# A change to a kernel

A Trainium2 kernel in raw Bass. Each change is traced through the code before it is run; then its result is given, and at the end why.

## The inputs

From the reference program:

~~~python
D_MODEL = 1024
BATCH = 1
SEQ = 1024
DEPTH = 1
DEC_BATCH = 8
DEC_SEQ = 4
PAST_LEN = 8192
PAGE_SIZE = 128
D_RG = D_MODEL
RG_BLOCKS = 8
RG_BLOCK_W = D_RG // RG_BLOCKS
RG_C = 8.0
CONV_W = 4
D_SSD = D_MODEL
SSD_HEAD_DIM = 64
SSD_HEADS = D_SSD // SSD_HEAD_DIM
SSD_GROUPS = 2
SSD_STATE = 128
SSD_CHUNK = 128
D_SSD_CONV = D_SSD + 2 * SSD_GROUPS * SSD_STATE
D_XA = D_MODEL
MEM_HEADS = 4
MEM_HEAD_DIM = D_XA // MEM_HEADS
N_MEM = 256
D_MIX = D_RG + D_SSD + D_XA
IN_SIZES = (D_RG, D_RG, D_SSD_CONV, D_SSD, SSD_HEADS, D_XA, D_XA)
D_IN = sum(IN_SIZES)
DEEPNORM_ALPHA = (2 * DEPTH) ** 0.25
DEEPNORM_BETA = (8 * DEPTH) ** -0.25
LN_EPS = 1e-5
RMS_EPS = 1e-5
kernel_name = 'hymba_style_rglru_ssd_memxattn_step'
~~~

The reference program's inputs, by name, type and shape:

~~~text
x_prompt: float32 [1, 1024, 1024]
x_sample: float32 [8, 4, 1024]
mem_prompt: float32 [1, 256, 1024]
state_rg_conv: float32 [1, 8, 3, 1024]
state_rg_h: float32 [1, 8, 1024]
state_ssd_conv: float32 [1, 8, 3, 1536]
state_ssd_h: float32 [1, 8, 16, 64, 128]
cache_mem_k: float32 [1, 8, 256, 4, 256]
cache_mem_v: float32 [1, 8, 256, 4, 256]
w_in: float32 [1, 1024, 6672]
rg_conv_w: float32 [1, 4, 1024]
rg_conv_b: float32 [1, 1024]
w_rg_a: float32 [1, 8, 128, 128]
b_rg_a: float32 [1, 1024]
w_rg_i: float32 [1, 8, 128, 128]
b_rg_i: float32 [1, 1024]
rg_lambda: float32 [1, 1024]
ssd_conv_w: float32 [1, 4, 1536]
ssd_conv_b: float32 [1, 1536]
ssd_dt_bias: float32 [1, 16]
ssd_a_log: float32 [1, 16]
ssd_d: float32 [1, 16]
ssd_norm_g: float32 [1, 1024]
w_mem_k: float32 [1, 1024, 1024]
w_mem_v: float32 [1, 1024, 1024]
w_out: float32 [1, 3072, 1024]
ln_g: float32 [1, 1024]
ln_b: float32 [1, 1024]
~~~

## The kernel

This version passes the check below. Parts that the changes do not touch are left out, as marked.

~~~python
from contextlib import ExitStack
import concourse.bass as bass
from concourse import mybir
import numpy as np
F32 = mybir.dt.float32
F32R = mybir.dt.float32r
ALU = mybir.AluOpType
ACT = mybir.ActivationFunctionType
AX = mybir.AxisListType
P = 128
D = 1024
NT = D // P
SEQ, NB, DS = 1024, 8, 4
ST = NB * DS
T = SEQ + ST
CW = T // 3
LP = SEQ - 2 * CW
K1 = 3
PADW = K1 + SEQ + NB * (K1 + DS)
CV = PADW - K1
XBC = 12
NG, HG, HD, NS = 2, 8, 64, 128
NH = NG * HG
Q = 128
NC = SEQ // Q
MH, MD, NM = 4, 256, 256
NTT = (T + P - 1) // P
ALPHA = 2.0 ** 0.25
EPS = 1e-5
UNIT = 1024
RAW, SLOTS = 3, 5
D_BCAST, D_TURN = 10, 13
STEPS = 2 * NC + NG
AHEAD = SLOTS - 1
PARTS = 4
U_RG = 0
U_ORG = U_RG + 2 * NT
U_XBC = U_ORG + 8
U_Z = U_XBC + XBC
U_OSSD = U_Z + NT
U_WK = U_OSSD + 8
U_WV = U_WK + NT
U_Q = U_WV + 8
U_XG = U_Q + NT
U_OXA = U_XG + NT
UNITS = U_OXA + 8
J_RG = 0
J_DT = J_RG + 2 * NT
J_XBC = J_DT + 1
J_Z = J_XBC + XBC
J_Q = J_Z + NT
J_XG = J_Q + NT
IN_SHAPES = dict(
# ... lines 54 to 59 left out
OUT_SHAPES = dict(
# ... lines 61 to 64 left out
    def __init__(self, eng, sem):
        self.eng, self.sem, self.n = eng, sem, 0
    def did(self, ins):
        ins.then_inc(self.sem, 1)
        self.n += 1
    def settle(self):
        self.eng.wait_ge(self.sem, self.n)
def sample(ap):
    return ap[:, SEQ:T].rearrange("p (b i) -> p b i", i=DS)
def padded_samples(ap):
    return ap[:, K1 + SEQ:PADW].rearrange("p (b j) -> p b j", j=K1 + DS)
def hybrid_step(nc, A, O):
    with ExitStack() as top:
        sem_names = {}
        def sem(name):
            s = top.enter_context(nc.semaphore(name))
            sem_names[name] = s
            return s
        def sb(stack, name, shape, dt=F32):
            return stack.enter_context(nc.sbuf_tensor(name, shape, dt))
# ... lines 85 to 92 left out
        bank = top.enter_context(nc.psum_tensor("bank", [P, 8, 512], F32))
        scratch = nc.dram_tensor("partial", [T, D], F32, kind="Internal").ap()
# ... lines 95 to 156 left out
        with ExitStack() as cs:
# ... lines 158 to 163 left out
            k_h = sb(cs, "k_h", [P, D])
            k_L = sb(cs, "k_L", [P, 2, HG, Q])
            k_EA = sb(cs, "k_EA", [P, 4, Q])
            k_xs = sb(cs, "k_xs", [P, 2, HG, HD])
            k_xd = sb(cs, "k_xd", [P, 2, HG, HD])
            k_bt = sb(cs, "k_bt", [P, 2, Q])
            e_EA = sb(cs, "e_EA", [P, NG, 4, ST])
            e_bt = sb(cs, "e_bt", [ST, NG, NS])
            e_bm = sb(cs, "e_bm", [ST, 2, NS])
            e_y = sb(cs, "e_y", [P, 4, DS])
        e_h = wraw[:, 0:2, :]
        e_xd = wraw[0:ST, 2, :].rearrange("p (g h d) -> p g h d", g=NG, h=HG)
        cg.close()
        with ExitStack() as cx:
# ... lines 178 to 227 left out
        k_y, k_st = sem("k_y"), sem("k_st")
        k_exp, k_ea = sem("k_exp"), sem("k_ea")
        k_zero, k_xt, k_m, k_yd, k_hd = sem("k_zero"), sem("k_xt"), sem("k_m"), sem("k_yd"), sem("k_hd")
        k_dec, k_hm = sem("k_dec"), sem("k_hm")
        e_b, e_hm = sem("e_b"), sem("e_hm")
        e_st, e_hd = sem("e_st"), sem("e_hd")
        hs_in = [sem(f"hs_in{i}") for i in range(2)]
        hs_out = [sem(f"hs_out{i}") for i in range(2)]
# ... lines 236 to 264 left out
        def split_ready(n):
            if n in lo_by_dve:
                return lo_dve, n - lo_by_dve[0] + 1
            return lo_done, n + 1 - (len(lo_by_dve) if n >= U_Q else 0)
        def enter_after(eng, name):
            eng.wait_ge(phase_done, 3 * phases[name])
        def end_phase(eng, name):
            eng.drain().then_inc(phase_done, 1)
            enter_after(eng, name)
        def part_source(n):
            s, half, tt = n // (2 * NTT), n % (2 * NTT) // NTT, n % NTT
            rows = slice(tt * P, min(T, tt * P + P))
            cols = slice(0, D) if s == 2 and half else slice(512 * half, 512 * half + 512)
            return (A["x_tok"] if s == 0 else scratch)[rows, cols]
        def step_decays(e):
            L = k_L[:, e % 2]
            return L if e >= 2 else L[0:ST].rearrange("p h i -> p (h i)")[:, 0:HG * ST].rearrange("p (h i) -> p h i", h=HG)
        def step_shape(e):
            return (ST, NC) if e < 2 else (Q, (e - 2) // 2)
        block = top.enter_context(nc.Block())
        @block.sync
        def _(sp):
            def load_units(a, b):
                for n in range(a, b):
                    if n >= RAW:
                        sp.wait_ge(*split_ready(n - RAW))
                    sp.dma_start(wraw[:, n % RAW, :], A["w_stream"][n]).then_inc(unit_landed[n % RAW], 16)
# ... lines 292 to 317 left out
            def load_state(b):
                sp.dma_start(e_h[:, b % 2, :], A["h0T"][b]).then_inc(hs_in[b % 2], 16)
            def store_state(b):
                sp.wait_ge(e_hd, NG * (b + 1))
                sp.dma_start(O["h_sample"][b], e_h[:, b % 2, :]).then_inc(hs_out[b % 2], 16)
            load_state(0)
# ... lines 324 to 329 left out
            store_state(NB - 1)
            sp.wait_ge(k_hd, 2 * NC)
            sp.dma_start(O["h_prompt"], k_h[:]).then_inc(stored, 16)
            for i in range(2):
# ... lines 334 to 342 left out
            def load_cache(n):
                if n >= 2:
                    sp.wait_ge(b_used, n - 1)
                src = A["cache_k"][n] if n < NB else A["cache_v"][n - NB]
                sp.dma_start(b_kv[:, n % 2, :], src.rearrange("p a c -> p (a c)")).then_inc(b_in[n % 2], 16)
# ... lines 348 to 358 left out
        def _(pool):
            def lo_units(a, b):
                for n in range(a, b):
                    pool.wait_ge(hi_done, n + 1)
                    nc.gpsimd.tensor_tensor(wlo[:, n % SLOTS, :], wraw[:, n % RAW, :],
                                            whi[:, n % SLOTS, :].bitcast(F32), ALU.subtract).then_inc(lo_done, 1)
            lo_units(0, U_Z + AHEAD)
            gtt = nc.gpsimd.tensor_tensor
            def decayed_x(e):
                q, tt = step_shape(e)
                g = e % 2
                pool.wait_ge(k_xt, e + 1)
                if e >= 4:
                    pool.wait_ge(k_st, e - 3)
                gtt(k_xd[:, g] if e >= 2 else e_xd[:, g], k_xs[0:q, g],
                    s_tok[0:q, tt, 32 + HG * g:32 + HG * g + HG].unsqueeze(2).to_broadcast([q, HG, HD]),
                    ALU.mult).then_inc(k_dec, 1)
            def decay_state(h, col, g, done):
                hv = h.rearrange("p (h d) -> p h d", h=HG)
                gtt(hv, hv, s_dec[:, col, HG * g:HG * g + HG].unsqueeze(2).to_broadcast([P, HG, HD]),
                    ALU.mult).then_inc(done, 1)
            def decay_prompt_state(e):
                g = e % 2
                pool.wait_ge(k_y, e + 1)
                pool.wait_ge(*((k_hd, e - 3) if e >= 4 else (k_zero, 1)))
                decay_state(k_h[:, 512 * g:512 * g + 512], (e - 2) // 2, g, k_hm)
            pool.wait_ge(*split_ready(U_Z + AHEAD - 1))
            for e in range(STEPS):
                if e >= 2:
                    b, g = (e - 2) // 2, e % 2
                    if e >= 4:
                        pool.wait_ge(e_st, e - 3)
                    gtt(e_bm[:, e % 2, :], e_bt[:, g, :], s_bat[:, b:b + 1].to_broadcast([ST, NS]),
                        ALU.mult).then_inc(e_b, 1)
                    pool.wait_ge(k_turned, e + 1)
                    pool.wait_ge(hs_in[b % 2], 16 * (b // 2 + 1))
# ... lines 395 to 418 left out
        def _(pe):
            mm = nc.tensor.matmul
            def split_product(out, lh, ll, rh, rl, first, last):
                mm(out, lh, rh, start=first, stop=False)
                mm(out, lh, rl, start=False, stop=False)
                return mm(out, ll, rh, start=False, stop=last)
            def project(j, wh, wl, m, bank_free):
                for c in range(3):
                    bank_free(c)
                    for k in range(NT):
                        if j == J_RG and c == 0:
                            pe.wait_ge(x_lo, k + 1)
                        cols = slice(CW * c, CW * c + CW)
                        last = split_product(bank[0:m, 3 * (j % 2) + c, 0:CW], wh[:, k * m:(k + 1) * m],
                                             wl[:, k * m:(k + 1) * m], xh[:, k, cols], xl[:, k, cols],
                                             k == 0, k == NT - 1)
                    last.then_inc(proj_ready, 1)
            def project_unit(j, n, bank_free):
                pe.wait_ge(*split_ready(n))
                project(j, whi[:, n % SLOTS, :], wlo[:, n % SLOTS, :], P, bank_free)
            def project_all(j, n, tiles, freed, before):
                for k in range(tiles):
                    def bank_free(c):
                        if k >= 2:
                            pe.wait_ge(freed, before + 3 * (k - 2) + c + 1)
                    project_unit(j + k, n + k, bank_free)
            def out_project(s, base, after_step=lambda n: None):
                banks = out_banks[s]
                def products(n, j, last_pair):
                    half, tt = n // NTT % 2, n % NTT
                    m = min(P, T - tt * P)
                    if tt == 0:
                        pe.wait_ge(*split_ready(base + 4 * half + j))
                    for k in (2 * j, 2 * j + 1):
                        u = (base + 4 * half + j) % SLOTS
                        wc = slice((k % 2) * 512, (k % 2) * 512 + 512)
                        bk = banks[n % len(banks)]
                        o = bank[0:m, bk[k // 4] if s == 1 else bk, :]
                        last = split_product(o, o_mh[:, n % 2, k, 0:m], o_ml[:, n % 2, k, 0:m], whi[:, u, wc],
                                             wlo[:, u, wc], k in ((0, 4) if s == 1 else (0,)),
                                             k in ((3, 7) if s == 1 else (7,)))
                    return last
                for n in range(2 * NTT * s, 2 * NTT * (s + 1)):
                    tt = n % NTT
                    def begin(n):
                        pe.wait_ge(mix_lo, n + 1)
                        if n >= len(banks):
                            pe.wait_ge(out_added, n - len(banks) + 1)
                    if tt < NTT - 2:
                        begin(n)
                        for j in range(4):
                            last = products(n, j, False)
                        last.then_inc(out_ready, 1)
                    elif tt == NTT - 2:
                        begin(n)
                        begin(n + 1)
                        for j in range(4):
                            last = products(n, j, True)
                            if j == 3:
                                last.then_inc(out_ready, 1)
                            last = products(n + 1, j, True)
                            last.then_inc(out_ready if j == 3 else out_unit, 1)
                    after_step(n)
            for i in range(NT):
                def x_bank_free(c):
                    if i:
                        pe.wait_ge(proj_evac, 3 * (i - 1) + c + 1)
                def g_bank_free(c):
                    if i:
                        pe.wait_ge(gate_used, 3 * (i - 1) + c + 1)
                project_unit(J_RG + 2 * i, U_RG + 2 * i, x_bank_free)
                project_unit(J_RG + 2 * i + 1, U_RG + 2 * i + 1, g_bank_free)
                pe.wait_ge(rg_conv, i + 1)
                pe.wait_ge(rw_in[i % 2], 16 * (i // 2 + 1))
                for c in range(3):
                    cols = slice(K1 + c * (CV // 3), K1 + (c + 1) * (CV // 3))
                    for w in range(2):
                        if 3 * i + c:
                            pe.wait_ge(rg_tanh, 2 * (3 * i + c) - 1 + w)
                        mm(bank[:, 6 + w, 0:CV // 3], r_w[:, i % 2, w * P:(w + 1) * P], r_u[:, cols],
                           start=True, stop=True).then_inc(rg_gates, 1)
            pe.wait_ge(d_lo, 1)
            pe.wait_ge(proj_evac, 3 * NT)
            project(J_DT, d_wh, d_wl, NH, lambda c: None)
            end_phase(pe, "R")
            def ssd_prelude(n):
                if n == D_BCAST:
                    pe.wait_ge(d_diag, 1)
                    mm(bank[:, 7, 0:16 * NH], d_ones, d_lw[:, 0:16 * NH],
                       start=True, stop=True).then_inc(d_bcast, 1)
                if n == D_TURN:
                    pe.wait_ge(d_decay, 1)
                    pe.wait_ge(d_free, 1)
                    for k in range(NTT):
                        m = min(P, T - k * P)
                        last = nc.tensor.transpose(bank[0:m, 7, k * 48:(k + 1) * 48], d_ts[:, k * P:k * P + m],
                                                   ident[0:48, 0:48])
                    last.then_inc(d_turned, 1)
            out_project(0, U_ORG, ssd_prelude)
            end_phase(pe, "O0")
            project_all(J_XBC, U_XBC, XBC, proj_evac, 3 * (NT + 1))
            end_phase(pe, "C")
            def before_scan(e):
                q, tt = step_shape(e)
                g = e % 2
                tk = slice(tt * P, tt * P + q)
                mask = s_maskr if e >= 2 else s_smaskr
                if e:
                    pe.wait_ge(k_m, e)
                for t in range(4):
                    nc.tensor.transpose(bank[0:q, 0, t * P:(t + 1) * P], mix[:, 4 * g + t, tk], ident[:])
                nc.tensor.transpose(bank[0:q, 1, 0:P], bc[:, g, tk], ident[:])
                last = mm(bank[0:q, 1, P:P + q], bc[:, g, tk], bc[:, 2 + g, tk], start=True, stop=True)
                if e >= 2:
                    b = (e - 2) // 2
                    pe.wait_ge(hs_in[b % 2], 16 * (b // 2 + 1))
                    for t in range(4):
                        last = mm(bank[:, 1, 2 * P + t * DS:2 * P + (t + 1) * DS],
                                  e_h[:, b % 2, 512 * g + t * P:512 * g + (t + 1) * P],
                                  bc[:, 2 + g, SEQ + DS * b:SEQ + DS * (b + 1)], start=True, stop=True)
                last.then_inc(k_turned, 1)
                if e >= 2:
                    pe.wait_ge(e_b, e - 1)
                    if e >= 4:
                        pe.wait_ge(k_hd, e - 3)
                    mm(bank[:, 6, :], e_bm[:, e % 2, :], e_xd[:, g].rearrange("p h d -> p (h d)"),
                       start=True, stop=True).then_inc(e_st, 1)
                if e:
                    pe.wait_ge(k_exp, e)
                banks = 1 if q < Q else 2
                hn = HG // banks
                for b in range(banks):
                    h0 = HG * g + hn * b
                    o = bank[0:q, 2 + b, 0:hn * q]
                    for h in range(hn):
                        mm(bank[0:q, 2 + b, h * q:(h + 1) * q], s_sel[:, h0 + h, 0:1].to_broadcast([48, q]),
                           s_acs[:, tk], start=(h == 0), stop=False, skip_group_check=True)
                    mm(o, s_acs[:, tk], s_nsel[:, h0:h0 + hn].unsqueeze(2).to_broadcast([48, hn, q]),
                       start=False, stop=False, skip_group_check=True)
                    last = mm(o, identr[0:q, 0:q], mask[0:q, 0:q].unsqueeze(1).to_broadcast([q, hn, q]),
                              start=False, stop=True, skip_group_check=True)
                last.then_inc(k_seg, 1)
                if e:
                    pe.wait_ge(k_ea, e)
                for t in range(4):
                    h = HG * g + 2 * t
                    last = mm(bank[:, 7, t * q:(t + 1) * q], s_sel[:, h:h + 2, :].rearrange("p a d -> p (a d)"),
                              s_acs[:, tk], start=True, stop=True)
                last.then_inc(k_bcast, 1)
            def finish_step(e):
                q, tt = step_shape(e)
                g = e % 2
                if e:
                    pe.wait_ge(k_yd, e)
                if e >= 2:
                    pe.wait_ge(*((k_hd, e - 3) if e >= 4 else (k_zero, 1)))
                    for t in range(4):
                        mm(bank[:, 4, t * Q:(t + 1) * Q], k_h[:, (4 * g + t) * P:(4 * g + t + 1) * P],
                           bc[:, 2 + g, tt * P:tt * P + Q], start=True, stop=True)
                pe.wait_ge(k_m, e + 1)
                decayed = step_decays(e)
                for h in range(HG):
                    r = HD * (h % 2)
                    last = mm(bank[r:r + HD, 5, (h // 2) * q:(h // 2 + 1) * q], k_xs[0:q, g, h, :], decayed[:, h, :],
                              start=True, stop=True)
                last.then_inc(k_y, 1)
                if e >= 2:
                    pe.wait_ge(k_dec, e + 1)
                    pe.wait_ge(*((e_hd, e) if e < STEPS - 1 else (k_hd, e - 2)))
                    mm(bank[:, 6, :], k_bt[:, g, :], k_xd[:, g].rearrange("p h d -> p (h d)"),
                       start=True, stop=True).then_inc(k_st, 1)
            for e in range(STEPS):
                before_scan(e)
                if e:
                    finish_step(e - 1)
            finish_step(STEPS - 1)
            end_phase(pe, "K")
            project_all(J_Z, U_Z, NT, gate_used, 3 * NT)
            end_phase(pe, "Z")
            def square_sums(n):
                if n == 2 * NTT:
                    pe.wait_ge(z_const, 1)
                    for g in range(NG):
                        pe.wait_ge(z_ssd, 3 * g + 3)
                        for tt in range(NTT):
                            m = min(P, T - tt * P)
                            last = mm(bank[0:m, 6, g * NTT + tt:g * NTT + tt + 1], z_ss[:, g, tt * P:tt * P + m],
                                      z_one[:, 0:1], start=True, stop=True)
                    last.then_inc(z_sum, 1)
            out_project(1, U_OSSD, square_sums)
            end_phase(pe, "O1")
            for t in range(NT):
                u = (U_WK + t) % SLOTS
                pe.wait_ge(*split_ready(U_WK + t))
                if t >= 4:
                    pe.wait_ge(kt_evac, t - 3)
                for k in range(NT):
                    if t == 0 and k % 4 == 0:
                        pe.wait_ge(m_lod, k // 4 + 1)
                    last = split_product(bank[:, t % 4, 0:NM], whi[:, u, k * P:(k + 1) * P], wlo[:, u, k * P:(k + 1) * P],
                                         m_h[:, k, :], m_l[:, k, :], k == 0, k == NT - 1)
                last.then_inc(kt_ready, 1)
            for half in range(2):
                pe.wait_ge(*split_ready(U_WV + 4 * half + 3))
                for mt in range(2):
                    for k in range(NT):
                        u = (U_WV + 4 * half + k // 2) % SLOTS
                        wc = slice((k % 2) * 512, (k % 2) * 512 + 512)
                        last = split_product(bank[:, 4 + 2 * half + mt, :], m_h[:, k, mt * P:(mt + 1) * P],
                                             m_l[:, k, mt * P:(mt + 1) * P], whi[:, u, wc], wlo[:, u, wc],
                                             k == 0, k == NT - 1)
                last.then_inc(v_ready, 1)
            end_phase(pe, "M")
            project_all(J_Q, U_Q, NT, proj_evac, 3 * (NT + 1 + XBC))
            pe.wait_ge(proj_evac, 3 * (NT + 1 + XBC + NT))
            def turn(t):
                pe.wait_ge(a_n, t + 1)
                if t:
                    pe.wait_ge(a_te, t)
                for i in range(NT):
                    last = nc.tensor.transpose(bank[:, 2 + i // 4, (i % 4) * P:(i % 4 + 1) * P],
                                               a_p[:, i // 2, (i % 2) * P:(i % 2 + 1) * P], ident[:])
                last.then_inc(a_t, 1)
            def attend(t):
                pe.wait_ge(a_te, t + 1)
                if t:
                    pe.wait_ge(a_od, t)
                for i in range(NT):
                    for m in range(2):
                        last = mm(bank[:, 4 + i // 4, (i % 4) * P:(i % 4 + 1) * P], vm[:, m, i * P:(i + 1) * P],
                                  a_pt[:, 2 * (i // 2) + m, :], start=(m == 0), stop=(m == 1))
                last.then_inc(a_o, 1)
            def sample_scores(b):
                pe.wait_ge(b_in[b % 2], 16 * (b // 2 + 1))
                for h in range(MH):
                    for d in range(2):
                        i = 2 * h + d
                        last = mm(bank[0:ST, 6 + h // 2, (h % 2) * NM:(h % 2 + 1) * NM], b_q[:, i, b * ST:(b + 1) * ST],
                                  b_kv[:, b % 2, i * NM:(i + 1) * NM], start=(b == 0 and d == 0 and h % 2 == 0),
                                  stop=(b == NB - 1 and d == 1), skip_group_check=True)
                last.then_inc(b_used, 1)
            pe.wait_ge(b_q_ready, 1)
            for t in range(NC):
                if t:
                    pe.wait_ge(a_e, t)
                for h in range(MH):
                    for d in range(2):
                        last = mm(bank[:, h // 2, (h % 2) * NM:(h % 2 + 1) * NM],
                                  mix[:, 2 * h + d, t * P:(t + 1) * P], kT[:, 2 * h + d, :], start=(d == 0), stop=(d == 1))
                last.then_inc(a_s, 1)
                if t:
                    attend(t - 1)
                sample_scores(t)
                turn(t)
            attend(NC - 1)
            pe.wait_ge(a_od, NC)
            def sample_values(b):
                n = NB + b
                pe.wait_ge(b_in[n % 2], 16 * (n // 2 + 1))
                for i in range(NT):
                    for m in range(2):
                        last = mm(bank[:, 6, i * ST + b * DS:i * ST + (b + 1) * DS],
                                  b_kv[:, n % 2, m * D + i * P:m * D + (i + 1) * P],
                                  b_pt[:, 2 * (i // 2) + m, b * DS:(b + 1) * DS], start=(m == 0), stop=(m == 1))
                last.then_inc(b_used, 1)
            for k in range(NT):
                def bank_free(c):
                    if k >= 2:
                        pe.wait_ge(gate_used, 6 * NT + 3 * (k - 2) + c + 1)
                project_unit(J_XG + k, U_XG + k, bank_free)
# ... lines 689 to 702 left out
        def _(act):
# ... lines 704 to 706 left out
            def hi_units(upto):
                for n in range(his[0], min(upto, UNITS)):
                    act.wait_ge(unit_landed[n % RAW], 16 * (n // RAW + 1))
                    if n >= SLOTS:
                        act.wait_ge(*unit_used(n - SLOTS))
                    fn(whi[:, n % SLOTS, :], wraw[:, n % RAW, :], ACT.Copy).then_inc(hi_done, 1)
                his[0] = max(his[0], min(upto, UNITS))
            def evac(j, c, dst):
                act.wait_ge(proj_ready, 3 * j + c + 1)
                fn(dst[:, CW * c:CW * c + CW], bank[:, 3 * (j % 2) + c, 0:CW], ACT.Copy).then_inc(proj_evac, 1)
            def evac_padded(j, c, dst):
                act.wait_ge(proj_ready, 3 * j + c + 1)
                src = bank[:, 3 * (j % 2) + c, 0:CW]
                if c < 2:
                    fn(dst[:, K1 + CW * c:K1 + CW * c + CW], src, ACT.Copy).then_inc(proj_evac, 1)
                else:
                    fn(dst[:, K1 + CW * c:K1 + SEQ], src[:, 0:LP], ACT.Copy)
                    fn(padded_samples(dst)[:, :, K1:], src[:, LP:CW].rearrange("p (b i) -> p b i", i=DS),
                       ACT.Copy).then_inc(proj_evac, 1)
            def gate_thirds(j, dst):
                for c in range(3):
                    act.wait_ge(proj_ready, 3 * j + c + 1)
                    fn(dst[:, CW * c:CW * c + CW], bank[:, 3 * (j % 2) + c, 0:CW], ACT.Tanh, scale=0.5).then_inc(gate_tanh, 1)
            def softplus_exp(turn, e):
                act.wait_ge(sp_dve, 2 * turn + 1)
                fn(e, e, ACT.Exp).then_inc(sp_act, 1)
            def softplus_log(turn, w, lw):
                act.wait_ge(sp_dve, 2 * turn + 2)
                fn(lw, w, ACT.Ln).then_inc(sp_act, 1)
            def out_steps(s, base, after_step=lambda n: None):
                part = o_full if s == 2 else o_half
                def load(n):
                    if n >= PARTS:
                        act.wait_ge(part_out[n % PARTS], 16 * (n // PARTS))
                    back = (2 * NTT,) if s < 2 or n % (2 * NTT) < NTT else (2 * NTT, NTT)
                    for b in back if s else ():
                        act.wait_ge(part_out[(n - b) % PARTS], 16 * ((n - b) // PARTS + 1))
                    src = part_source(n)
                    act.dma_start(part[0:src.shape[0], n % PARTS, 0:src.shape[1]], src).then_inc(part_in[n % PARTS], 16)
                def store(n):
                    act.wait_ge(out_added, n + 1)
                    if part_source(n).shape[1] == D:
                        act.wait_ge(ln_done, 2 * (n - 5 * NTT) + 2)
                    src = part_source(n)
                    tt = n % NTT
                    dst = O["y"][tt * P:tt * P + src.shape[0]] if src.shape[1] == D else (
                        scratch[tt * P:tt * P + src.shape[0], 512 * (n // NTT % 2):512 * (n // NTT % 2) + 512])
                    act.dma_start(dst, part[0:src.shape[0], n % PARTS, 0:src.shape[1]]).then_inc(part_out[n % PARTS], 16)
# ... lines 755 to 822 left out
            def ssd_prelude(q):
                if q == 0:
                    act.wait_ge(d_in, 64)
                    own.did(fn(s_maskr[:], d_c1[:], ACT.Copy))
                    own.did(fn(s_smaskr[:], d_c2[:], ACT.Copy))
                    own.did(fn(s_sel[:], d_c3[:].unsqueeze(2).to_broadcast([48, NH, HD]), ACT.Copy))
                    own.did(fn(s_nsel[:], d_c3[:], ACT.Copy, scale=-1.0))
                    own.did(fn(d_hp[:, 2:3], d_hp[:, 1:2], ACT.Exp))
# ... lines 831 to 862 left out
            for e in range(STEPS):
                q, _ = step_shape(e)
                act.wait_ge(k_seg, e + 1)
                if e >= 2:
                    act.wait_ge(k_y, e - 1)
                    fn(k_L[:, e % 2].rearrange("p (a h) i -> p a (h i)", a=2), bank[:, 2:4, :], ACT.Exp).then_inc(k_exp, 1)
                else:
                    fn(step_decays(e), bank[0:ST, 2, 0:HG * ST].rearrange("p (h i) -> p h i", h=HG),
                       ACT.Exp).then_inc(k_exp, 1)
                act.wait_ge(k_bcast, e + 1)
                if e >= 3:
# ... lines 874 to 889 left out
            def deviations(q):
                if q == 0:
                    act.wait_ge(z_sum, 1)
                    act.wait_ge(z_const, 2)
                    sums = bank[:, 6, 0:NG * NTT].rearrange("p (g t) -> p g t", g=NG)
                    fn(z_r[:, :, 0:NC], sums[:, :, 0:NC], ACT.Sqrt, scale=1.0 / (4 * P), bias=z_one[:, 1:2]).then_inc(z_std, 1)
                    fn(z_r[0:ST, :, NC:NTT], sums[0:ST, :, NC:NTT], ACT.Sqrt, scale=1.0 / (4 * P),
                       bias=z_one[0:ST, 1:2]).then_inc(z_std, 1)
# ... lines 898 to 917 left out
            def exps(src, mx, sm, dst, ready):
                for h in range(MH):
                    last = fn(dst[:, h, :], src(h), ACT.Exp, scale=MD ** -0.5, bias=mx[:, h:h + 1],
                              accum_out=sm[:, h:h + 1])
                    if h < MH - 1:
                        own.did(last)
                last.then_inc(ready, 1)
# ... lines 925 to 947 left out
        def _(dve):
            own = Steps(dve, dve_step)
            tt_, ts_, stt = nc.vector.tensor_tensor, nc.vector.tensor_scalar, nc.vector.scalar_tensor_tensor
            copy = nc.vector.tensor_copy
            def softplus_begin(z, e):
                stt(e, z, -1.0, z, ALU.mult, ALU.min).then_inc(sp_dve, 1)
            def softplus_add(turn, e, w):
                dve.wait_ge(sp_act, 2 * turn + 1)
                ts_(w, e, 1.0, None, ALU.add).then_inc(sp_dve, 1)
            def softplus_end(turn, z, e, w, lw, out):
                dve.wait_ge(sp_act, 2 * turn + 2)
                for step in (lambda: stt(w, w, -1.0, e, ALU.add, ALU.subtract),
                             lambda: tt_(lw, lw, w, ALU.subtract),
                             lambda: stt(out, z, 0.0, lw, ALU.max, ALU.add)):
                    own.did(step())
                    own.settle()
            def convolve(src, dst, w, b, ready):
                own.did(ts_(dst[:, K1:PADW], src[:, 0:CV], w(0), b, ALU.mult, ALU.add))
                for k in range(1, 4):
                    own.settle()
                    last = stt(dst[:, K1:PADW], src[:, k:k + CV], w(k), dst[:, K1:PADW], ALU.mult, ALU.add)
                    if k < 3:
                        own.did(last)
                last.then_inc(ready, 1)
            def edges(dst, src):
                copy(dst[:, 0:3], src[:, SEQ:SEQ + K1])
                copy(dst[:, 3:27].rearrange("p (b j) -> p b j", j=K1), padded_samples(src)[:, :, DS:DS + K1])
            def fill_history(dst, state):
                own.did(copy(padded_samples(dst)[:, :, 0:K1], state.rearrange("p (b j) -> p b j", j=K1)))
            def gate_thirds(j, n, buf, kept=None):
                for c in range(3):
                    dve.wait_ge(gate_tanh, 3 * n + c + 1)
                    cols = slice(CW * c, CW * c + CW)
                    if c == 2 and kept is not None:
                        own.did(stt(kept, buf[:, SEQ:T], 1.0, bank[:, 3 * (j % 2) + c, LP:CW], ALU.add, ALU.mult))
                        cols = slice(CW * c, SEQ)
                    stt(buf[:, cols], buf[:, cols], 1.0, bank[:, 3 * (j % 2) + c, 0:cols.stop - cols.start], ALU.add,
                        ALU.mult).then_inc(gate_used, 1)
                dve.wait_ge(gate_used, 3 * n + 3)
            def out_steps(s, after_step=lambda q: None, before_first=lambda: None):
# ... lines 988 to 992 left out
                for n in range(n0, n0 + 2 * NTT + 1):
                    if n < n0 + 2 * NTT:
                        m = min(P, T - n % NTT * P)
                        dve.wait_ge(mix_hi, n + 1)
                        tt_(o_ml[:, n % 2, :, 0:m], mix[:, :, n % NTT * P:n % NTT * P + m],
                            o_mh[:, n % 2, :, 0:m].bitcast(F32), ALU.subtract).then_inc(mix_lo, 1)
                    if n == n0:
# ... lines 1000 to 1017 left out
                    else:
                        last = tt_(half, half, bank[0:m, bk, :], ALU.add)
                    last.then_inc(out_added, 1)
                    after_step(r - n0)
# ... lines 1022 to 1033 left out
            def lo_unit(n):
                dve.wait_ge(hi_done, n + 1)
                tt_(wlo[:, n % SLOTS, :], wraw[:, n % RAW, :], whi[:, n % SLOTS, :].bitcast(F32),
                    ALU.subtract).then_inc(lo_dve, 1)
            for k in range(NT):
                dve.wait_ge(x_hi, k + 1)
                tt_(xl[:, k, :], mix[:, k, :], xh[:, k, :].bitcast(F32), ALU.subtract).then_inc(x_lo, 1)
            dve.wait_ge(d_hi, 1)
            tt_(d_wl[:], d_w[:], d_wh[:].bitcast(F32), ALU.subtract).then_inc(d_lo, 1)
            dve.wait_ge(rpar_in, 48)
            own.did(ts_(r_tmp[:, 0, :], r_par[:, :, 7], -1.0, None, ALU.mult))
# ... lines 1045 to 1053 left out
            for i in range(NT):
                fill_history(r_xpad, r_state[:, i, :])
                own.settle()
                dve.wait_ge(proj_evac, 3 * i + 3)
                edges(r_edge[:, i, :], r_xpad)
                convolve(r_xpad, r_u, lambda k: r_par[:, i, k:k + 1], r_par[:, i, 4:5], rg_conv)
                gate_thirds(J_RG + 2 * i + 1, i, r_g)
                dve.wait_ge(rg_conv, i + 1)
                dve.wait_ge(rg_tanh, 6 * i + 6)
                cols = slice(K1, K1 + CV)
                own.did(stt(r_v[:, cols], r_v[:, cols], 1.0, r_u[:, cols], ALU.add, ALU.mult))
                dve.wait_ge(rg_decay, 2 * i + 2)
                stt(r_t[:, cols], r_xpad[:, cols], 1.0, r_t[:, cols], ALU.add, ALU.mult).then_inc(rg_s, 1)
                dve.wait_ge(rg_root, i + 1)
                own.settle()
                own.did(tt_(r_v[:, cols], r_v[:, cols], r_xpad[:, cols], ALU.mult))
                own.did(nc.vector.memset(padded_samples(r_a)[:, :, K1 - 1:K1], 0.0))
                own.settle()
                own.did(copy(padded_samples(r_v)[:, :, K1 - 1:K1], r_h0[:, i, :].unsqueeze(2)))
                own.settle()
                own.did(nc.vector.tensor_tensor_scan(r_th[:, cols], r_a[:, cols], r_v[:, cols], 0.0, ALU.mult, ALU.add))
                own.settle()
                copy(r_last[:, i, 0:1], r_th[:, K1 + SEQ - 1:K1 + SEQ])
                copy(r_last[:, i, 1:9].unsqueeze(2), padded_samples(r_th)[:, :, K1 + DS - 1:K1 + DS])
                stt(mix[:, i, 0:SEQ], r_th[:, K1:K1 + SEQ], 0.5, r_g[:, 0:SEQ], ALU.mult, ALU.mult)
                stt(sample(mix[:, i, :]), padded_samples(r_th)[:, :, K1:], 0.5, sample(r_g), ALU.mult,
                    ALU.mult).then_inc(gate_mixed, 1)
            end_phase(dve, "R")
            def ssd_prelude(q):
                r = "p (c i) -> p c i"
                if q == -1:
                    own.did(nc.vector.memset(d_ts[:], 0.0))
                    own.did(nc.vector.memset(s_acs[:].bitcast(F32), 0.0))
                    own.settle()
                elif q == 0:
                    dve.wait_ge(proj_evac, 3 * NT + 3)
                    softplus_begin(d_ts[0:NH, :], d_da[:])
                elif q == 1:
                    softplus_add(1, d_da[:], d_acum[:])
                elif q == 3:
                    softplus_end(1, d_ts[0:NH, :], d_da[:], d_acum[:], d_lw[:], d_ts[0:NH, :])
                elif q == 4:
                    own.did(nc.vector.memset(d_ones, 1.0))
                    own.did(ts_(d_da[:], d_ts[0:NH, :], d_hp[:, 2:3], -1.0, ALU.mult, ALU.mult))
                    own.settle()
                elif q == 6:
                    dve.wait_ge(d_in, 64)
                    for k in range(NTT):
                        m = min(P, T - k * P)
                        keep = d_keep[:, 0:Q] if k < NC else d_keep[:, Q:Q + ST]
                        nc.vector.tensor_tensor_scan(d_acum[:, k * P:k * P + m], keep, d_da[:, k * P:k * P + m], 0.0,
                                                     ALU.mult, ALU.add).then_inc(d_acum_ready, 1)
                    dve.wait_ge(d_acum_ready, NTT)
                    own.did(copy(d_al[:, 0:NC], d_acum[:, 0:SEQ].rearrange(r, i=Q)[:, :, Q - 1]))
                    own.settle()
                    copy(d_al[:, NC:16], sample(d_acum)[:, :, DS - 1]).then_inc(d_last, 1)
                elif q == 7:
                    dve.wait_ge(d_last, 1)
                    for cols, al, i in ((slice(0, SEQ), d_al[:, 0:NC], Q), (slice(SEQ, T), d_al[:, NC:16], DS)):
                        last = tt_(d_da[:, cols].rearrange(r, i=i), al.unsqueeze(2).to_broadcast([NH, 8, i]),
                                   d_acum[:, cols].rearrange(r, i=i), ALU.subtract)
                        if i == Q:
                            own.did(last)
                    last.then_inc(d_rows, 1)
                    dve.wait_ge(d_hi, 2)
                    own.did(tt_(s_acs[32:48, :], d_acum[:], s_acs[0:NH, :].bitcast(F32), ALU.subtract))
                    dve.wait_ge(d_exp, 1)
                    dve.wait_ge(ident_in, 16)
                    tt_(d_dg, ident[0:NH, 0:NH].unsqueeze(1).to_broadcast([NH, 16, NH]),
                        d_el[:].unsqueeze(2).to_broadcast([NH, 16, NH]), ALU.mult).then_inc(d_diag, 1)
                elif q == D_BCAST + 2:
                    dve.wait_ge(d_bcast, 1)
                    copy(s_dec[:].rearrange("p a b -> p (a b)"), bank[:, 7, 0:16 * NH]).then_inc(d_free, 1)
                elif q == D_TURN + 1:
                    dve.wait_ge(d_turned, 1)
                    own.did(copy(s_tok[:, 0:NC, :].rearrange("p a b -> p (a b)"), bank[:, 7, 0:NC * 48]))
                    own.did(copy(s_tok[0:ST, NC, :], bank[0:ST, 7, NC * 48:NTT * 48]))
            out_steps(0, ssd_prelude)
            end_phase(dve, "O0")
            dve.wait_ge(dw_in, 96)
            own.did(ts_(c_par[:].rearrange("p a b -> p (a b)"), c_par[:].rearrange("p a b -> p (a b)"), 0.5, None, ALU.mult))
            own.did(nc.vector.memset(c_xpad[:, 0:K1], 0.0))
            def finish_xbc(k):
                dve.wait_ge(c_tanh, k + 1)
                dst = mix[:, k, :] if k < NT else bc[:, k - NT, :]
                y = c_y[:, k % 2]
                stt(dst[:, 0:SEQ], c_t[:, K1:K1 + SEQ], 1.0, y[:, K1:K1 + SEQ], ALU.add, ALU.mult)
                stt(sample(dst), padded_samples(c_t)[:, :, K1:], 1.0, padded_samples(y)[:, :, K1:], ALU.add,
                    ALU.mult).then_inc(c_out, 1)
            for k in range(XBC):
                if k:
                    dve.wait_ge(c_conv, k)
                fill_history(c_xpad, c_state[:, k, :])
                own.settle()
                dve.wait_ge(proj_evac, 3 * (NT + 1 + k) + 3)
                edges(c_edge[:, k, :], c_xpad)
                convolve(c_xpad, c_y[:, k % 2], lambda i: c_par[:, k, i:i + 1], c_par[:, k, 4:5], c_conv)
                if k:
                    finish_xbc(k - 1)
            finish_xbc(XBC - 1)
            end_phase(dve, "C")
            nc.vector.memset(k_h[:], 0.0).then_inc(k_zero, 1)
            def decays(e):
                q, tt = step_shape(e)
                g = e % 2
                dve.wait_ge(k_turned, e + 1)
                if e >= 2:
                    dve.wait_ge(k_y, e - 1)
                    dve.wait_ge(k_dec, e - 1)
                if e >= 4:
                    dve.wait_ge(k_st, e - 3)
                tt_(k_xs[0:q, g], bank[0:q, 0, :].rearrange("p (h d) -> p h d", h=HG),
                    s_tok[0:q, tt, HG * g:HG * g + HG].unsqueeze(2).to_broadcast([q, HG, HD]), ALU.mult).then_inc(k_xt, 1)
                own.did(copy(k_bt[:, g, :] if e >= 2 else e_bt[:, g, :], bank[0:q, 1, 0:P]))
                if e >= 2:
                    b = (e - 2) // 2
                    mine = slice(b * DS, (b + 1) * DS)
                    own.did(tt_(e_y[:], e_EA[:, g, :, mine], bank[:, 1, 2 * P:2 * P + 4 * DS].rearrange(
                        "p (t i) -> p t i", t=4), ALU.mult))
                    own.settle()
                    y = mix[:, 4 * g:4 * g + 4, SEQ:T][:, :, mine]
                    own.did(tt_(y, y, e_y[:], ALU.add))
                    dve.wait_ge(e_st, e - 1)
                    dve.wait_ge(e_hm, e - 1)
                    h = e_h[:, b % 2, 512 * g:512 * g + 512]
                    tt_(h, h, bank[:, 6, :], ALU.add).then_inc(e_hd, 1)
                dve.wait_ge(k_exp, e + 1)
                L = step_decays(e)
                tt_(L, L, bank[0:q, 1, P:P + q].unsqueeze(1).to_broadcast([q, HG, q]), ALU.mult).then_inc(k_m, 1)
            def finish_step(e):
                q, tt = step_shape(e)
                g = e % 2
                dve.wait_ge(k_y, e + 1)
                within = bank[:, 5, 0:4 * q].rearrange("p (t i) -> p t i", t=4)
                if e >= 2:
                    dve.wait_ge(k_ea, e + 1)
                    own.did(tt_(k_EA[:], k_EA[:], bank[:, 4, :].rearrange("p (t i) -> p t i", t=4), ALU.mult))
                    own.settle()
                    own.did(tt_(k_EA[:], k_EA[:], within, ALU.add))
                    own.settle()
                    within = k_EA
                for t in range(4):
                    x = mix[:, 4 * g + t, tt * P:tt * P + q]
                    last = stt(x, x, s_cp[:, 4 * g + t, 0:1], within[:, t, :], ALU.mult, ALU.add)
                    if t < 3:
                        own.did(last)
                last.then_inc(k_yd, 1)
                if e >= 2:
                    dve.wait_ge(k_st, e - 1)
                    dve.wait_ge(k_hm, e - 1)
                    h = k_h[:, 512 * g:512 * g + 512]
                    tt_(h, h, bank[:, 6, :], ALU.add).then_inc(k_hd, 1)
            for e in range(STEPS):
                decays(e)
                if e:
                    finish_step(e - 1)
            finish_step(STEPS - 1)
            end_phase(dve, "K")
            nc.vector.memset(z_one[:, 0:1], 1.0).then_inc(z_const, 1)
            nc.vector.memset(z_one[:, 1:2], EPS).then_inc(z_const, 1)
            def channel_gain(k):
                dve.wait_ge(z_sqd, k + 1)
                ts_(mix[:, k, :], mix[:, k, :], s_cp[:, k, 1:2], None, ALU.mult).then_inc(z_g, 1)
            for k in range(NT):
                gate_thirds(J_Z + k, NT + k, z_t)
                stt(mix[:, k, :], mix[:, k, :], 0.5, z_t[:], ALU.mult, ALU.mult).then_inc(gate_mixed, 1)
                if k:
                    channel_gain(k - 1)
            channel_gain(NT - 1)
            end_phase(dve, "Z")
            def inverse_rms():
                dve.wait_ge(z_std, 2)
                own.did(nc.vector.reciprocal(z_r[:, :, 0:NC], z_r[:, :, 0:NC]))
                own.did(nc.vector.reciprocal(z_r[0:ST, :, NC:NTT], z_r[0:ST, :, NC:NTT]))
                own.settle()
            out_steps(1, before_first=inverse_rms)
            end_phase(dve, "O1")
            for k in (0, 4):
                dve.wait_ge(m_hid, k // 4 + 1)
                tt_(m_l[:, k:k + 4, :], m_raw[:, k:k + 4, :], m_h[:, k:k + 4, :].bitcast(F32), ALU.subtract).then_inc(m_lod, 1)
            for n in lo_by_dve:
                lo_unit(n)
            end_phase(dve, "M")
            own.did(nc.vector.memset(b_q[:], 0.0))
            own.settle()
            dve.wait_ge(proj_evac, 3 * (NT + 1 + XBC + NT))
            copy(b_q[:].rearrange("p t (b j) -> p t b j", j=ST + DS)[:, :, :, 0:DS],
                 mix[:, :, SEQ:T].rearrange("p t (b i) -> p t b i", i=DS)).then_inc(b_q_ready, 1)
            def attn_out(t):
                dve.wait_ge(a_o, t + 1)
                copy(mix[:, :, t * P:(t + 1) * P].rearrange("p (a b) i -> p a b i", a=2),
                     bank[:, 4:6, :].rearrange("p a (b i) -> p a b i", i=P)).then_inc(a_od, 1)
            def maxima(out, scores, ready):
                own.did(nc.vector.tensor_reduce(out.rearrange("p (a b) -> p a b", a=2),
                                                scores.rearrange("p a (b m) -> p a b m", m=NM), AX.X, ALU.max))
                own.settle()
                ts_(out, out, -(MD ** -0.5), None, ALU.mult).then_inc(ready, 1)
            for t in range(NC):
                dve.wait_ge(a_s, t + 1)
                maxima(a_mx[:, t % 2, :], bank[:, 0:2, :], a_m)
                if t:
                    attn_out(t - 1)
                dve.wait_ge(a_e, t + 1)
                own.did(nc.vector.reciprocal(a_sm[:, t % 2, :], a_sm[:, t % 2, :]))
                own.settle()
                tt_(a_p, a_p, a_sm[:, t % 2, :].unsqueeze(2).to_broadcast([P, MH, NM]), ALU.mult).then_inc(a_n, 1)
            dve.wait_ge(b_used, NB)
            maxima(b_mx[:], bank[0:ST, 6:8, :], b_m)
            attn_out(NC - 1)
            dve.wait_ge(b_e, 1)
            own.did(nc.vector.reciprocal(b_sm[:], b_sm[:]))
            own.settle()
            tt_(b_p[:], b_p[:], b_sm[:].unsqueeze(2).to_broadcast([ST, MH, NM]), ALU.mult).then_inc(b_n, 1)
            for k in range(NT):
                gate_thirds(J_XG + k, 2 * NT + k, a_row, b_g[:, k, :])
                stt(mix[:, k, 0:SEQ], mix[:, k, 0:SEQ], 0.5, a_row[:, 0:SEQ], ALU.mult, ALU.mult).then_inc(gate_mixed, 1)
            dve.wait_ge(b_used, 2 * NB)
            own.settle()
            own.did(stt(mix[:, :, SEQ:T], bank[:, 6, 0:NT * ST].rearrange("p (t i) -> p t i", i=ST), 0.5, b_g[:],
                        ALU.mult, ALU.mult))
            end_phase(dve, "X")
            out_steps(2)
            end_phase(dve, "O2")
OFFSETS = dict(rg_x=0, rg_gate=D, xbc=2 * D, z=2 * D + XBC * P, dt=3 * D + XBC * P, q=3 * D + XBC * P + NH)
OFFSETS["xa_gate"] = OFFSETS["q"] + D
def tiles_of_channels(a):
    n, c = a.shape
    return a.reshape(n, c // P, P).transpose(2, 1, 0)
def lay_out(i):
    w_in, w_out, w_k, w_v = i["w_in"][0], i["w_out"][0], i["w_mem_k"][0], i["w_mem_v"][0]
    def channel_unit(w, c):
        return w[:, c:c + P].reshape(NT, P, P).transpose(1, 0, 2).reshape(P, UNIT)
    def token_unit(w, half, j):
        return w[2 * P * j:2 * P * (j + 1), 512 * half:512 * half + 512].reshape(2, P, 512).transpose(1, 0, 2).reshape(P, UNIT)
    stream = []
    for t in range(NT):
        stream += [channel_unit(w_in, OFFSETS["rg_x"] + t * P), channel_unit(w_in, OFFSETS["rg_gate"] + t * P)]
    stream += [token_unit(w_out[0:D], h, j) for h in range(2) for j in range(4)]
    stream += [channel_unit(w_in, OFFSETS["xbc"] + t * P) for t in range(XBC)]
    stream += [channel_unit(w_in, OFFSETS["z"] + t * P) for t in range(NT)]
    stream += [token_unit(w_out[D:2 * D], h, j) for h in range(2) for j in range(4)]
    stream += [channel_unit(w_k, t * P) for t in range(NT)]
    stream += [token_unit(w_v, h, j) for h in range(2) for j in range(4)]
    stream += [channel_unit(w_in, OFFSETS["q"] + t * P) for t in range(NT)]
    stream += [channel_unit(w_in, OFFSETS["xa_gate"] + t * P) for t in range(NT)]
    stream += [token_unit(w_out[2 * D:3 * D], h, j) for h in range(2) for j in range(4)]
    x_tok = np.concatenate([i["x_prompt"][0], i["x_sample"].reshape(ST, D)])
    f = np.float32
    upper = np.arange(P)[None, :] >= np.arange(P)[:, None]
# ... lines 1303 to 1329 left out
def kernel(**inputs):
# ... lines 1331 to 1334 left out
    A = {k: nc.dram_tensor(f"in_{k}", s, F32, kind="ExternalInput").ap() for k, s in IN_SHAPES.items()}
    O = {k: nc.dram_tensor(f"out_{k}", s, F32, kind="ExternalOutput").ap() for k, s in OUT_SHAPES.items()}
# ... lines 1337 to 1339 left out
    def tokens(a):
        return a.transpose(2, 1, 0).reshape(a.shape[2], -1)
# ... lines 1342 to 1351 left out
~~~

## The check

Each version is built for the chip and then run in the instruction-level simulator with its race detector on. The run must end, and the outputs must be finite and agree with the reference within bounds. A version can fail by a data race, a semaphore race, a deadlock, NaN or inf, wrong values, a read of memory that it has not written, or a refusal by the build. The simulator fills memory that was never written with NaN and refuses most reads of bytes that still belong to an earlier tile.

## Change 1, to the kernel above

~~~diff
--- before.py
+++ after.py
@@ -537,12 +537,6 @@
                                   e_h[:, b % 2, 512 * g + t * P:512 * g + (t + 1) * P],
                                   bc[:, 2 + g, SEQ + DS * b:SEQ + DS * (b + 1)], start=True, stop=True)
                 last.then_inc(k_turned, 1)
-                if e >= 2:
-                    pe.wait_ge(e_b, e - 1)
-                    if e >= 4:
-                        pe.wait_ge(k_hd, e - 3)
-                    mm(bank[:, 6, :], e_bm[:, e % 2, :], e_xd[:, g].rearrange("p h d -> p (h d)"),
-                       start=True, stop=True).then_inc(e_st, 1)
                 if e:
                     pe.wait_ge(k_exp, e)
                 banks = 1 if q < Q else 2
@@ -565,6 +559,12 @@
                     last = mm(bank[:, 7, t * q:(t + 1) * q], s_sel[:, h:h + 2, :].rearrange("p a d -> p (a d)"),
                               s_acs[:, tk], start=True, stop=True)
                 last.then_inc(k_bcast, 1)
+                if e >= 2:
+                    pe.wait_ge(e_b, e - 1)
+                    if e >= 4:
+                        pe.wait_ge(k_hd, e - 3)
+                    mm(bank[:, 6, :], e_bm[:, e % 2, :], e_xd[:, g].rearrange("p h d -> p (h d)"),
+                       start=True, stop=True).then_inc(e_st, 1)
             def finish_step(e):
                 q, tt = step_shape(e)
                 g = e % 2
@@ -1173,13 +1173,14 @@
                     own.settle()
                     y = mix[:, 4 * g:4 * g + 4, SEQ:T][:, :, mine]
                     own.did(tt_(y, y, e_y[:], ALU.add))
+                dve.wait_ge(k_exp, e + 1)
+                L = step_decays(e)
+                tt_(L, L, bank[0:q, 1, P:P + q].unsqueeze(1).to_broadcast([q, HG, q]), ALU.mult).then_inc(k_m, 1)
+                if e >= 2:
                     dve.wait_ge(e_st, e - 1)
                     dve.wait_ge(e_hm, e - 1)
                     h = e_h[:, b % 2, 512 * g:512 * g + 512]
                     tt_(h, h, bank[:, 6, :], ALU.add).then_inc(e_hd, 1)
-                dve.wait_ge(k_exp, e + 1)
-                L = step_decays(e)
-                tt_(L, L, bank[0:q, 1, P:P + q].unsqueeze(1).to_broadcast([q, HG, q]), ALU.mult).then_inc(k_m, 1)
             def finish_step(e):
                 q, tt = step_shape(e)
                 g = e % 2
~~~

### Trace

1. Hunks.
- Hunk 1 (PE `before_scan`): removes the `e_b` and `k_hd` waits and the bank 6 matmul (`e_st`) from just after `k_turned`.
- Hunk 2: adds the same block after `k_bcast`, behind the bank 2, 3 and 7 matmuls.
- Hunk 3 (DVE `decays`): the `k_exp` wait and the `L` multiply (`k_m`, reads bank 1) move ahead of the `e_h` add (`e_st`, `e_hm`, `e_hd`, reads bank 6).
No operand, shape or buffer is new. STEPS = 18.

2. New orders for e >= 2.
PE `before_scan(e)`: waits `k_m` e, gives `k_turned` e+1; waits `k_exp` e, gives `k_seg` e+1; waits `k_ea` e, gives `k_bcast` e+1; waits `e_b` e-1 and `k_hd` e-3, gives `e_st` e-1. Then `finish_step(e-1)`.
DVE `decays(e)`: `k_xt` e+1, copies, `k_m` e+1, then waits `e_st` e-1, gives `e_hd` e-1. Then `finish_step(e-1)`.

3. Is there a wait cycle?
- e=2: `e_st` 1 needs `e_b` 1, the Pool's first instruction for e=2. DVE's `k_m` 3 needs `k_exp` 3, which needs `k_seg` 3 and `k_y` 1; both come before PE's `e_b` wait.
- e=4: `k_hd` 1 comes from DVE `finish_step(2)`, after `decays(3)`, needing `k_st` 1 from PE `finish_step(2)`, which precedes `before_scan(4)`. Pool's `e_st` 1 wait is long met.
- PE `finish_step(3)` waits `k_m` 4 and `e_hd` 3; `decays(4)` gives `e_hd` 3 after `e_st` 3, issued earlier on PE.
- e=17: `e_st` 16 needs `k_hd` 14 from `finish_step(15)`; `finish_step(16)` needs `e_hd` 16, `finish_step(17)` needs `k_hd` 15.
- `k_ea` e now precedes `e_st` e-1. Its ACT lines and Pool lines 395-418 are left out. `k_ea` e already preceded `finish_step(e-1)` on PE.
The printed lines form no cycle.

4. Bank 6 sequence: `e_st` write (step e), DVE add `e_hd` e-1, `k_st` write of `finish_step(e-1)` behind `pe.wait_ge(e_hd, e-1)`, DVE add `k_hd` e-2, next `e_st` write behind `k_hd` (e+1)-3 = e-2. Every link is explicit for e >= 4.
For e=3 there is no `k_hd` wait, and `finish_step(1)` writes nothing to bank 6. What orders the e=3 write after DVE's e=2 read (`e_hd` 1)?

5. In the kernel before the change, `before_scan(3)` opened with `pe.wait_ge(k_m, 3)`, and in `decays(2)` the `k_m` multiply came after `tt_(h, h, bank[:, 6, :], ALU.add).then_inc(e_hd, 1)`. So `k_m` 3 covered that read. Now `k_m` 3 is given before the add, and this link is gone.

6. Does another PE wait between the e=2 and e=3 bank 6 matmuls cover it? PE sequence:
- `finish_step(1)`: `k_yd` 1 (DVE `finish_step(0)`, before `decays(2)`), `k_m` 2.
- `before_scan(3)`: `k_m` 3, `hs_in[0]` 16 (DMA), `k_exp` 3, `k_ea` 3, `e_b` 2.
`k_exp` 3: ACT at e=2 waits `k_seg` 3 and `k_y` 1, PE counts only. ACT's further wait sits under `if e >= 3:`, after `k_bcast` e+1. `k_ea` 3 must precede `k_bcast` 4, so it belongs to ACT's e=2 trip, where that branch does not run; the lines themselves (874-889) are left out.
`e_b` 2: the Pool at e=3 has no `e_st` wait (`if e >= 4`). Its printed waits up to there are `k_turned` 3, `hs_in`, `k_xt` (`decayed_x`, at most 3 for step 2), `k_y` and `k_zero`. `k_xt` 3 is the first instruction of `decays(2)`, before the add. No printed Pool wait names `e_hd`; `k_xt` 4 needs `k_turned` 4 and belongs to step 3, after the `e_b` product that opens that trip. The placing of these calls is left out.
DVE's add at e=2 therefore has no path to PE's e=3 matmul. PE writes all of bank 6 while DVE may still read it. The Trainium skill, "PSUM — Partial Sum Buffer", states that two engines on one bank and quadrant at once collide, and the hardware does not arbitrate. This is an unordered write after read.

7. Banks 0 and 1: `before_scan(e+1)` writes them after `k_m` e+1. The DVE readers of these banks (`k_xs` product, `k_bt` copy, `e_y` product, `L` multiply) all still come at or before the `k_m` instruction. This stays closed.

8. `e_h`: PE's read in `before_scan(e+1)` touches the other half, or a new slot behind `hs_in`. `store_state` waits `e_hd` 2(b+1), counted unchanged. The add follows PE's read through `k_turned` e+1.

9. `e_bm` slot e%2: the Pool rewrites it behind `e_st` e-3, the matmul of step e-2. The wait moved with nothing lost. `e_xd` and `e_bt` are written at e=0,1, ordered as before: `e_xd` through `e_b` and the Pool's queue, `e_bt` through the Pool's `k_xt` waits.

10. Weighing: no deadlock follows, and values are computed as before. The one fault is bank 6, read by DVE's `e_h` add at e=2 and overwritten by the e=3 `e_st` matmul, whose only ordering was `k_m` 3. The race detector should report this data race early in phase K.

Verdict before the run: it fails with a data race (chance of passing: 17 in 100).

### Result

The version failed with a data race.

~~~text
PsumBankConflict: PSUM bank conflict (core 0): PE WRITE(bank) and the earlier DVE READ(bank) both use PSUM bank 6, partitions 0-31, and nothing orders them: the earlier instruction is DVE instruction #369 and engine PE is only synchronized with DVE instructions through #368.
Prior Instruction I-10255 : DVE TensorTensor wait:S[e_hm]>=1 out=[dt.float32@wraw_set:[[3072, 128], [1, 512]]] in=[dt.float32@wraw_set:[[3072, 128], [1, 512]], dt.float32@bank_set+3072:[[4096, 128], [1, 512]]] op=AluOpType.add  update:S[e_hd]++1
Current Instruction I-3662 :  PE Matmult wait:S[e_b]>=2 out=[dt.float32@bank_set+3072:[[4096, 128], [1, 512]]] in=[dt.float32@wraw_set+2560:[[3072, 32], [1, 512]], dt.float32@e_bm_set+128:[[256, 32], [1, 128]]] start_tensor_calc=True stop_tensor_calc=True tile_size=(32, 128) tile_position=(0, 0)  update:S[e_st]++1
~~~

## Trying a fix

Step 6 found this fault. DVE #369, updating `e_hd` and waiting `e_hm` 1, is its e=2 add; PE's matmul waiting `e_b` 2 is e=3, on bank 6. PE knows DVE through #368. The repair must supply `e_hd` 1 there; `k_hd` serves later steps.

~~~diff
--- before.py
+++ after.py
@@ -562,4 +562,6 @@
                 if e >= 2:
                     pe.wait_ge(e_b, e - 1)
+                    if e == 3:
+                        pe.wait_ge(e_hd, 1)
                     if e >= 4:
                         pe.wait_ge(k_hd, e - 3)
~~~

At e=3, `e_hd` 1 puts the DVE read before the bank 6 write. DVE reaches that add through `k_m` 3, `e_st` 1 and `e_hm` 1, none needing the blocked matmul. Before the change, `k_m` 3 carried the same dependency earlier on PE. `e_hd` 2 comes after `e_st` 2, so the count is safe. The remaining risk is a second ordering fault involving a left-out Pool or ACT line; it looks small. Chance of passing: 92 in 100.

The patched version passed the check.

The pass confirms that `e_hd` 1 orders the e=3 bank 6 write after the e=2 add, and that no second fault shows in the simulator; the patched version was not run on a chip. It cures the fault and keeps both moves. It makes that matmul, and what follows it on PE, wait for the add. The forecast's "none needing the blocked matmul" rests, for `e_hm` 1, on left-out Pool lines.

## Why change 1 failed

The deciding rule comes from the Trainium skill, "PSUM — Partial Sum Buffer": two engines on one bank and quadrant need a semaphore between them, since the hardware does not arbitrate. Before the change, `pe.wait_ge(k_m, e)` supplied it at e=3, because the `k_m` multiply followed the bank 6 add on DVE.

A chip is exposed too, depending on timing (not run): an overlap raises `PSUM_COLLISION` with wrong reads, and an early matmul would put step 3's product into step 2's state.

The trace in hindsight. Steps 4 to 6 decided it, and their conclusion holds. One detail of step 6 was false: it counts `k_y` and `k_zero` among the Pool's waits before `e_b` 2, but they belong to `decay_prompt_state`, whose call for step 2 needs `k_y` 3 from PE's `finish_step(2)`, and PE reaches that only after its wait on `e_b` 2.

Step 6 rested on left-out ACT and Pool lines for the sources of `k_ea` 3 and `e_b` 2; the message settles that doubt, since it shows that PE had no later synchronization with DVE. Step 3's absence of a cycle and step 9's ordering of `e_xd` and `e_bt` also leaned on left-out lines; the patched version, with the same instruction order plus one wait, passed in the simulator.

To carry over. When an instruction that increments a semaphore is moved ahead of a PSUM access on the same engine, list the later accesses by other engines to the same bank and quadrant that relied on that semaphore. Check the first trips by hand, where a guard such as `if e >= 4:` skips the explicit wait.
